# A change to a kernel

A Trainium2 kernel in raw Bass. Each change is traced through the code before it is run; then its result is given, and at the end why.

## The inputs

From the reference program:

~~~python
D_MODEL = 1024
BATCH = 1
SEQ = 512
DEPTH = 1
N_MEM = 256
POOL_WIDTH = D_MODEL
POOL_WINDOWS = (2, 4, 8, 16)
POOL_GROUPS = len(POOL_WINDOWS)
POOL_GROUP_DIM = POOL_WIDTH // POOL_GROUPS
LRU_WIDTH = D_MODEL
LRU_HEADS = 8
LRU_HEAD_DIM = LRU_WIDTH // LRU_HEADS
LRU_CONV = 4
LRU_C = 8.0
SCONV_WIDTH = D_MODEL
SCONV_K = 3
N_BRANCH = 3
SPLIT_POINTS = (POOL_WIDTH,
                POOL_WIDTH + LRU_WIDTH,
                POOL_WIDTH + LRU_WIDTH + SCONV_WIDTH,
                POOL_WIDTH + LRU_WIDTH + 2 * SCONV_WIDTH,
                POOL_WIDTH + LRU_WIDTH + 3 * SCONV_WIDTH)
IN_COLS = POOL_WIDTH + LRU_WIDTH + 3 * SCONV_WIDTH + N_BRANCH * D_MODEL
X_HEADS = 4
X_HEAD_DIM = D_MODEL // X_HEADS
D_FF = -(-8 * D_MODEL // (3 * 256)) * 256
ALPHA = (2 * DEPTH) ** 0.25
BETA = (8 * DEPTH) ** -0.25
LN_EPS = 1e-5
kernel_name = "hybrid_pool_rglru_shortconv_deepnorm"
~~~

The reference program's inputs, by name, type and shape:

~~~text
x: float32 [1, 512, 1024]
mem: float32 [1, 256, 1024]
w_in: float32 [1, 1024, 8192]
b_in: float32 [1, 8192]
pool_w: float32 [1, 4, 256, 256]
pool_scale: float32 [1, 1024]
lru_conv_w: float32 [1, 4, 1024]
lru_conv_b: float32 [1, 1024]
lru_w_r: float32 [1, 8, 128, 128]
lru_b_r: float32 [1, 1024]
lru_w_i: float32 [1, 8, 128, 128]
lru_b_i: float32 [1, 1024]
lru_lambda: float32 [1, 1024]
lru_w_out: float32 [1, 1024, 1024]
sconv_w: float32 [1, 3, 1024]
sconv_w_out: float32 [1, 1024, 1024]
w_mix_out: float32 [1, 1024, 1024]
xa_w_q: float32 [1, 1024, 1024]
xa_w_k: float32 [1, 1024, 1024]
xa_w_v: float32 [1, 1024, 1024]
xa_w_o: float32 [1, 1024, 1024]
ffn_w_gate: float32 [1, 1024, 2816]
ffn_w_up: float32 [1, 1024, 2816]
ffn_w_down: float32 [1, 2816, 1024]
ln_g: float32 [1, 3, 1024]
ln_b: float32 [1, 3, 1024]
~~~

## The kernel

This version passes the check below. Parts that the changes do not touch are left out, as marked.

~~~python
from contextlib import ExitStack
import concourse.bass as bass
from concourse import mybir
ALU = mybir.AluOpType
ACT = mybir.ActivationFunctionType
AX = mybir.AxisListType
F32 = mybir.dt.float32
F32R = mybir.dt.float32r
P = 128
SPLIT_SLOTS = 4
RAW_SLOTS = 2
LOOKAHEAD = SPLIT_SLOTS - 1
LN_EPS = 1e-5
POOL_WINDOWS = (2, 4, 8, 16)
POOL_PAD = max(POOL_WINDOWS)
LRU_TAPS = 4
SCONV_TAPS = 3
TINY = 2.0 ** -100
(B_POOL, B_LRU, B_B, B_C, B_H, B_GATE0, B_GATE1, B_GATE2, POOL_SCALE, LRU_W0, LRU_W1, LRU_W2, LRU_W3,
 LRU_B, RATE_R_B, RATE_I_B, LAMBDA, SC_W0, SC_W1, SC_W2, DECAY, DECAY_EXP) = range(22)
class Signal:
    def __init__(self, sem, credit=0):
        self.sem, self.credit = sem, credit
    def done(self, n):
        return n + (1 + self.credit)
def hybrid_layer(nc, x, mem, w_in, b_in, pool_w, pool_scale, lru_conv_w, lru_conv_b, lru_w_r, lru_b_r,
                 lru_w_i, lru_b_i, lru_lambda, lru_w_out, sconv_w, sconv_w_out, w_mix_out, xa_w_q,
                 xa_w_k, xa_w_v, xa_w_o, ffn_w_gate, ffn_w_up, ffn_w_down, ln_g, ln_b, out):
    _, SEQ, D = x.shape
    M = mem.shape[1]
    FF = ffn_w_gate.shape[2]
    DEPTH = w_in.shape[0]
    ALPHA = (2 * DEPTH) ** 0.25
    KT = D // P
    TT = SEQ // P
    MT = M // P
    HT = FF // P
    HEADS = 4
    HD = D // HEADS
    SCORE_SCALE = float(HD) ** -0.5
    GROUPS = len(POOL_WINDOWS)
    COLS = 2048 // KT
    HALF = D // 2
    assert DEPTH == 1 and SEQ == 512 and COLS == 256 and HD == 256 and D == 1024
    A_BODY, B_BODY, F_BODY, G_BODY = 12, 20, 4, 4
    A_ITERS, B_ITERS, F_ITERS = GROUPS, KT // 4, HT // 2
    HEAD_STEPS = 6
# ... lines 48 to 54 left out
    G_ITERS = (HT - 6) // G_BODY
    G_TAIL = HT - G_ITERS * G_BODY
    STEPS = G0 + HT
    S_UNIT = 3
    with ExitStack() as ctx:
        def sb(name, shape, dt=F32, where=ctx):
            return where.enter_context(nc.sbuf_tensor(name, shape, dt))
        def signal(name, credit=0):
            return Signal(ctx.enter_context(nc.semaphore(name)), credit)
# ... lines 64 to 73 left out
        cur = sb("cur", [P, DECAY_EXP + 1, 2])
# ... lines 75 to 83 left out
        neg_max = sb("neg_max", [P, TT])
        row_sum = sb("row_sum", [P, TT])
        inv_sum = sb("inv_sum", [P, TT])
        with ExitStack() as scope:
            lru_h = sb("lru_h", [P, KT, SEQ], F32R, scope)
            lru_l = sb("lru_l", [P, KT, SEQ], F32R, scope)
            cnv_h = sb("cnv_h", [P, KT, SEQ], F32R, scope)
            cnv_l = sb("cnv_l", [P, KT, SEQ], F32R, scope)
        with ExitStack() as scope:
            sb("branches", [P, 4 * KT - 2, SEQ], F32, scope)
            u1 = sb("u1", [P, POOL_PAD + SEQ], F32, scope)
        st_h = sb("st_h", [P, SPLIT_SLOTS, SEQ], F32R)
        st_l = sb("st_l", [P, SPLIT_SLOTS, SEQ], F32R)
        gb = sb("gb", [P, 2, D])
        xnat = sb("xnat", [P, TT, D])
        kT_h = sb("kT_h", [P, 2, M], F32R)
        kT_l = sb("kT_l", [P, 2, M], F32R)
        v_h = sb("v_h", [P, 2, MT, HD], F32R)
        v_l = sb("v_l", [P, 2, MT, HD], F32R)
        qT_h = sb("qT_h", [P, 2, SEQ], F32R)
        qT_l = sb("qT_l", [P, 2, SEQ], F32R)
# ... lines 105 to 107 left out
        with ExitStack() as scope:
            u = (sb("u", [P, POOL_PAD + SEQ], F32, scope)[:], u1[:])
            ws = (sb("ws", [P, SEQ], F32, scope)[:], act32[:, KT - 1, :])
            p_h = sb("p_h", [P, 2, SEQ], F32R, scope)
            p_l = sb("p_l", [P, 2, SEQ], F32R, scope)
            zl = sb("zl", [P, LRU_TAPS - 1 + SEQ], F32, scope)
            v = sb("v", [P, 2, SEQ], F32, scope)
            vr_h = sb("vr_h", [P, 2, SEQ], F32R, scope)
            vr_l = sb("vr_l", [P, 2, SEQ], F32R, scope)
            c = sb("c", [P, 2, SEQ], F32, scope)
            ch = sb("ch", [P, SCONV_TAPS - 1 + SEQ], F32, scope)
            o = sb("o", [P, 2, SEQ], F32, scope)
            rt = sb("rt", [P, SEQ], F32, scope)
            ae = sb("ae", [P, SEQ], F32, scope)
            sq = sb("sq", [P, SEQ], F32, scope)
            ig = sb("ig", [P, SEQ], F32, scope)
        with ExitStack() as scope:
            gates = sb("gates", [P, 3, 2, SEQ], F32, scope)
            memT_h = sb("memT_h", [P, KT, M], F32R, scope)
            memT_l = sb("memT_l", [P, KT, M], F32R, scope)
            mem_nat = sb("mem_nat", [P, MT, D], F32, scope)
            pT_h = sb("pT_h", [P, MT, SEQ], F32R, scope)
            pT_l = sb("pT_l", [P, MT, SEQ], F32R, scope)
        with ExitStack() as scope:
            rows = sb("rows", [P, 2, P], F32, scope)
            tok1 = sb("tok1", [P, POOL_PAD], F32, scope)
        hidden = sb("hidden", [P, HT, SEQ])
        ps = ctx.enter_context(nc.psum_tensor("ps", [P, 8, 512], F32))
        x_in = [ctx.enter_context(nc.semaphore(f"x_in{t}")) for t in range(TT)]
        rows_in = ctx.enter_context(nc.semaphore("rows_in"))
        first_in = ctx.enter_context(nc.semaphore("first_in"))
        raw_in = [ctx.enter_context(nc.semaphore(f"raw_in{n}")) for n in range(RAW_SLOTS)]
        small_in = ctx.enter_context(nc.semaphore("small_in"))
        mem_in = ctx.enter_context(nc.semaphore("mem_in"))
        res_in = ctx.enter_context(nc.semaphore("res_in"))
        gb_in = ctx.enter_context(nc.semaphore("gb_in"))
        stored = ctx.enter_context(nc.semaphore("stored"))
        consts = signal("consts")
        ident_set = signal("ident_set")
        iv_done = signal("iv_done", 2)
# ... lines 148 to 163 left out
        r_full = signal("r_full")
        i_full = signal("i_full", 2)
        t_full = signal("t_full")
        e_full = signal("e_full")
        sq_full = signal("sq_full")
# ... lines 169 to 192 left out
        lru_step = signal("lru_step", 1)
# ... lines 194 to 207 left out
        CONV, POOL, LRU, SCONV, OUT, LN = 3, 3, 8, 3, 3, 4
        def merge_at(pair, step, l):
            return pair * 10 + 2 * step + l
        def cols(w, first):
            return w[0].rearrange("(k p) n -> p k n", p=P)[:, :, bass.ds(first, COLS)]
        def k_rows(w, first):
            return w[0].rearrange("(k p) n -> p k n", p=P)[:, bass.ds(first, 2), :]
        LOADS = {"A": (0, 0, 3, 2), "B": (12, 8, 5, 5), "C": (22, 18, 0, 0), "D": (24, 20, 0, 0),
                 "E": (30, 26, 0, 0), "F": (32, 28, 1, 1), "G": (43, 39, 1, 1)}
        FIRST = {"A": A0, "B": B0, "C": C0, "D": D0, "E": E0, "F": F0, "G": G0}
        BODY = {"A": A_BODY, "B": B_BODY, "C": 0, "D": 0, "E": 0, "F": F_BODY, "G": G_BODY}
        def wait_raw(eng, phase, it, unit):
            per_body = BODY[phase] // 2
            if per_body and unit >= per_body:
                it, unit = it + 1, unit - per_body
            n = unit // 2 if not (phase == "A" and unit > S_UNIT) else (unit - unit % 2) // 2 - unit % 2
            before, each = LOADS[phase][unit % 2], LOADS[phase][2 + unit % 2]
            eng.wait_ge(raw_in[unit % 2], 16 * (it * each + (before + n + 1)))
        def step_no(phase, it, s):
            return it * BODY[phase] + (FIRST[phase] + s)
        def is_small(phase, s):
            return phase == "A" and s % A_BODY // 2 == S_UNIT
        def raw_part(phase, s):
            r, half = s // 2 % RAW_SLOTS, s % 2
            size = 512 if is_small(phase, s) else 1024
            return raw[:, r, half * size:(half + 1) * size], size
        block = ctx.enter_context(nc.Block())
        @block.sync
        def _(sp):
            def load(phase, it, unit, *copies, sem=None):
                sp.wait_ge(w_lo.sem, w_lo.done(step_no(phase, it, 2 * unit - 3)))
                for dst, src in copies:
                    sp.dma_start(dst, src).then_inc(sem or raw_in[unit % 2], 16)
            def slot(unit):
                return raw[:, unit % RAW_SLOTS, :]
            def col_slot(unit):
                return slot(unit).rearrange("p (k n) -> p k n", k=KT)
            def row_slot(unit):
                return slot(unit).rearrange("p (k n) -> p k n", k=2)
# ... lines 247 to 253 left out
            def rest_of_a(i, c0):
                load("A", i, 2, (col_slot(2), cols(w_in, c0 + 3 * D)))
                load_small(i)
                load("A", i, 4, (col_slot(4), cols(w_in, c0 + 4 * D)))
                load("A", i, 5, (col_slot(5), cols(w_in, c0 + 2 * D)))
            def load_small(i):
                small = slot(3)
                load("A", i, S_UNIT,
                     (small[:, 0:512].rearrange("p (k n) -> p k n", k=2),
                      pool_w[0].rearrange("g (k p) n -> p (g k) n", p=P)[:, bass.ds(i * 2, 2), :]),
                     (small[:, 512:768].rearrange("p (h n) -> p h n", h=2),
                      lru_w_r[0].rearrange("h p n -> p h n")[:, bass.ds(i * 2, 2), :]),
                     (small[:, 768:1024].rearrange("p (h n) -> p h n", h=2),
                      lru_w_i[0].rearrange("h p n -> p h n")[:, bass.ds(i * 2, 2), :]),
                     sem=small_in)
# ... lines 269 to 300 left out
        def _(pool):
            nc.gpsimd.memset(ident[:], 0.0).then_inc(ident_set.sem, 1)
            pool.wait_ge(ident_set.sem, ident_set.done(0))
            nc.gpsimd.affine_select(out=ident[:], in_=ident[:], compare_op=ALU.not_equal, fill=1.0, base=0,
# ... lines 305 to 307 left out
            def tiles(w):
                return w.rearrange("o (t p) -> (o t) p", p=P)
# ... lines 310 to 313 left out
                n = w.shape[0]
                pool.dma_start(rows[at % P:at % P + n, at // P, :], w).then_inc(rows_in, 16)
                at += n
            pool.sem_inc(iv_done.sem, iv_done.credit)
            with pool.Fori(0, A_ITERS) as i:
                for l in range(2):
                    j = i * 2 + l
                    pool.wait_ge(conv_step.sem, conv_step.done(j * CONV + 2))
                    pool.wait_ge(i_full.sem, i_full.done(j))
                    nc.gpsimd.tensor_tensor(ig[:], ig[:], v[:, l, :], ALU.mult).then_inc(iv_done.sem, 1)
            pool.wait_ge(lru_step.sem, lru_step.done(LRU * KT - 1))
            pool.wait_ge(out_step.sem, out_step.done(OUT * KT - 1))
            pool.dma_start(mem_nat[:], mem[0].rearrange("(t p) d -> p t d", p=P)).then_inc(mem_in, 16)
            for k in range(LOOKAHEAD):
                pool.wait_ge(st_hi.sem, st_hi.done(k))
                nc.gpsimd.tensor_tensor(st_l[:, k, :], act32[:, k, :], st_h[:, k, :].bitcast(F32),
                                        ALU.subtract).then_inc(st_lo.sem, 1)
            pool.wait_ge(weights_used.sem, weights_used.done(C0 - 1))
            pool.dma_start(xnat[:], x[0].rearrange("(t p) d -> p t d", p=P)).then_inc(res_in, 16)
# ... lines 333 to 338 left out
        def _(pe):
            def mm3(dst, st, st_lo_part, mv_, mv_lo_part, start, stop):
                nc.tensor.matmul(dst, st, mv_, start=start, stop=False)
                nc.tensor.matmul(dst, st, mv_lo_part, start=False, stop=False)
                return nc.tensor.matmul(dst, st_lo_part, mv_, start=False, stop=stop)
            def weights_ready(phase, it, s):
                pe.wait_ge(w_lo.sem, w_lo.done(step_no(phase, it, s)))
            def col_unit(phase, it, unit, bank, mh, ml, width=SEQ):
                for half in range(2):
                    s = 2 * unit + half
                    weights_ready(phase, it, s)
                    h_, l_ = (w[:, s % SPLIT_SLOTS, :].rearrange("p (k n) -> p k n", k=4) for w in (wh, wl))
                    for l in range(2):
                        for k in range(4):
                            last = mm3(ps[:, bank + l, 0:width],
                                       h_[:, k, l * P:(l + 1) * P], l_[:, k, l * P:(l + 1) * P],
                                       mh[:, 4 * half + k, :], ml[:, 4 * half + k, :],
                                       half == 0 and k == 0, half == 1 and k == 3)
                    last.then_inc(weights_used.sem, 1)
            def turn(src, tile, bank, width=4):
                for half in range(2):
                    for n in range(width):
                        k = 4 * half + n
                        last = nc.tensor.transpose(ps[:, bank + half, n * P:(n + 1) * P],
                                                   src[:, tile, k * P:(k + 1) * P], ident[:])
                    last.then_inc(xt_full.sem, 1)
# ... lines 365 to 374 left out
            with pe.Fori(0, A_ITERS) as i:
                j1 = i * 2 + 1
                pe.wait_ge(i_full.sem, i_full.done(i * 2 - 2))
                col_unit("A", i, 0, 0, xT_h, xT_l)
                pe.wait_ge(i_full.sem, i_full.done(i * 2 - 1))
                col_unit("A", i, 1, 2, xT_h, xT_l)
                pe.wait_ge(sconv_step.sem, sconv_step.done(i * (2 * SCONV) - SCONV))
# ... lines 382 to 405 left out
            with pe.Fori(0, B_ITERS) as i:
                pe.wait_ge(i_full.sem, i_full.done(KT - 2))
                pe.wait_ge(merge_step.sem, merge_step.done(i * 20 + (merge_at(-1, 1, 1))))
                col_unit("B", i, 0, 0, xT_h, xT_l)
                pe.wait_ge(i_full.sem, i_full.done(KT - 1))
                pe.wait_ge(merge_step.sem, merge_step.done(i * 20 + (merge_at(-1, 3, 1))))
                col_unit("B", i, 1, 2, xT_h, xT_l)
# ... lines 413 to 416 left out
                pe.wait_ge(gate_full.sem, gate_full.done(i * 12 - 1))
                pe.wait_ge(lru_step.sem, lru_step.done(LRU * KT - 1))
                col_unit("B", i, 3, 6, lru_h, lru_l)
                pe.wait_ge(gate_full.sem, gate_full.done(i * 12 + 1))
# ... lines 421 to 435 left out
            def accumulate(slot, bank, t, start, stop):
                for half in range(2):
                    last = mm3(ps[:, bank + half, :],
                               st_h[:, slot, t * P:(t + 1) * P], st_l[:, slot, t * P:(t + 1) * P],
                               wh[:, slot, half * HALF:(half + 1) * HALF], wl[:, slot, half * HALF:(half + 1) * HALF],
                               start, stop)
                return last
            def k_ready(phase, it, s, stage):
                weights_ready(phase, it, s)
                pe.wait_ge(st_lo.sem, st_lo.done(stage))
            def k_outer(phase, it, s, stage, start):
                k_ready(phase, it, s, stage)
                for t in range(TT):
                    last = accumulate(s % SPLIT_SLOTS, 2 * t, t, start, False)
                last.then_inc(weights_used.sem, 1)
            def last_four(phase, s0, stage0, t, bank):
                for n in range(4):
                    if t == 0:
                        k_ready(phase, 0, s0 + n, stage0 + n)
                    last = accumulate((s0 + n) % SPLIT_SLOTS, bank, t, False, n == 3)
                    if t == TT - 1:
                        last.then_inc(weights_used.sem, 1)
                if t < TT - 1:
                    last.then_inc(tok_full.sem, 1)
# ... lines 460 to 475 left out
            def turn_probs(h):
                pe.wait_ge(norm_step.sem, norm_step.done(5 * h + 4))
                for m in range(MT):
                    for t in range(TT):
                        last = nc.tensor.transpose(ps[:, 6 + m, t * P:(t + 1) * P],
                                                   probs[:, t, m * P:(m + 1) * P], ident[:])
                    last.then_inc(pT_full.sem, 1)
            def weigh_values(h):
                pe.wait_ge(pT_lo.sem, pT_lo.done(MT * h + 1))
                for d in range(2):
                    for m in range(MT):
                        last = mm3(ps[:, d, :], v_h[:, h % 2, m, d * P:(d + 1) * P], v_l[:, h % 2, m, d * P:(d + 1) * P],
                                   pT_h[:, m, :], pT_l[:, m, :], m == 0, m == MT - 1)
                    last.then_inc(pv_full.sem, 1)
# ... lines 490 to 538 left out
            def e_bank(t):
                return (2 * t + 2) % 8
# ... lines 541 to 561 left out
            def turn_x2(t, bank):
                pe.wait_ge(ln_step.sem, ln_step.done(LN * (TT + t) + 3))
                turn(xnat, t, bank)
# ... lines 565 to 608 left out
        def _(act):
            def split(phase, it, s):
                s += LOOKAHEAD
                act.wait_ge(weights_used.sem, weights_used.done(step_no(phase, it, s - SPLIT_SLOTS)))
                if is_small(phase, s):
                    act.wait_ge(small_in, 48 * (it + 1))
                elif s % 2 == 0:
                    wait_raw(act, phase, it, s // 2)
                src, size = raw_part(phase, s)
                nc.scalar.activation(wh[:, s % SPLIT_SLOTS, 0:size], src, ACT.Copy).then_inc(w_hi.sem, 1)
            def turned(first, t, bank, dst, width):
                for half in range(2):
                    act.wait_ge(xt_full.sem, xt_full.done(first + half))
                    nc.scalar.activation(dst[:, 4 * half:4 * half + 4, t * P:(t + 1) * P],
                                         ps[:, bank + half, :].rearrange("p (k q) -> p k q", k=4),
                                         ACT.Copy).then_inc(xt_hi.sem, 1)
            def stage(source_ready, src, n, slot):
                source_ready()
                nc.scalar.activation(st_h[:, slot, :], src, ACT.Copy).then_inc(st_hi.sem, 1)
            def stage_c(k):
                stage(lambda: act.wait_ge(merge_step.sem, merge_step.done(merge_at(k // 2, 4, k % 2))),
                      act32[:, k, :], k, k % SPLIT_SLOTS)
            def stage_e(k):
                stage(lambda: act.wait_ge(ot_full.sem, ot_full.done(k)), act32[:, k, :], k, k % SPLIT_SLOTS)
            def deviation(n, t, bank):
                tile = n * TT + t
                act.wait_ge(ln_step.sem, ln_step.done(LN * tile))
                nc.scalar.activation(ps[:, bank:bank + 2, :].rearrange("p b n -> p (b n)"), xnat[:, t, :],
                                     ACT.Square, bias=neg_mean[:, t:t + 1],
                                     accum_out=squares[:, t:t + 1]).then_inc(squares_done.sem, 1)
                act.wait_ge(squares_done.sem, squares_done.done(tile))
                nc.scalar.activation(dev[:, t:t + 1], squares[:, t:t + 1], ACT.Sqrt, scale=1.0 / D,
                                     bias=eps[:]).then_inc(dev_full.sem, 1)
            for s in (p_hi, i_full, gate_full, silu_full):
                act.sem_inc(s.sem, s.credit)
            for t in range(TT):
                turned(2 * t, t, 2 * t, xT_h, P)
                if t == 1:
                    act.wait_ge(first_in, 16)
                    nc.scalar.activation(wh[:, 0, :], raw[:, 0, 0:1024], ACT.Copy).then_inc(w_hi.sem, 1)
            wait_raw(act, "A", 0, 0)
            nc.scalar.activation(wh[:, 1, :], raw[:, 0, 1024:2048], ACT.Copy).then_inc(w_hi.sem, 1)
            split("A", 0, -1)
            act.wait_ge(soft_step.sem, soft_step.done(1))
            nc.scalar.activation(soft[:, 2, :], soft[:, 1, :], ACT.Exp).then_inc(soft_exp.sem, 1)
            def gate_chain(i, l):
                j = i * 2 + l
                act.wait_ge(weights_used.sem, weights_used.done(step_no("A", i, 7)))
                act.wait_ge(lru_step.sem, lru_step.done(j * LRU - 1))
                nc.scalar.activation(rt[:], ps[:, 2 * l, :], ACT.Sigmoid,
                                     bias=cur[:, RATE_R_B, l:l + 1]).then_inc(r_full.sem, 1)
                nc.scalar.activation(ig[:], ps[:, 2 * l + 1, :], ACT.Sigmoid,
                                     bias=cur[:, RATE_I_B, l:l + 1]).then_inc(i_full.sem, 1)
                act.wait_ge(r_full.sem, r_full.done(j))
                nc.scalar.activation(ae[:], rt[:], ACT.Exp, scale=cur[:, DECAY_EXP, l:l + 1]).then_inc(e_full.sem, 1)
                act.wait_ge(e_full.sem, e_full.done(j))
                nc.scalar.activation(rt[:], rt[:], ACT.Tanh, scale=cur[:, DECAY, l:l + 1]).then_inc(t_full.sem, 1)
                act.wait_ge(lru_step.sem, lru_step.done(j * LRU))
                nc.scalar.activation(sq[:], sq[:], ACT.Sqrt).then_inc(sq_full.sem, 1)
            split("A", 0, 0)
            with act.Fori(0, A_ITERS) as i:
                for s in range(A_BODY):
                    if s:
                        split("A", i, s)
                    if s in (2, 3):
                        l = s - 2
                        j = i * 2 + l
                        if l == 0:
# ... lines 677 to 679 left out
                        nc.scalar.activation(zl[:, LRU_TAPS - 1:], ps[:, l, :], ACT.Identity,
                                             bias=cur[:, B_LRU, l:l + 1]).then_inc(zl_full.sem, 1)
                        act.wait_ge(zl_full.sem, zl_full.done(j))
                        act.wait_ge(iv_done.sem, iv_done.done(j - 2))
                        nc.scalar.activation(v[:, l, :], zl[:, 0:SEQ], ACT.Identity,
                                             scale=cur[:, LRU_W0, l:l + 1],
                                             bias=cur[:, LRU_B, l:l + 1]).then_inc(v_tap0.sem, 1)
                    if s in (3, 4):
                        j = i * 2 + (s - 3)
                        act.wait_ge(conv_step.sem, conv_step.done(j * CONV + 2))
                        nc.scalar.activation(vr_h[:, s - 3, :], v[:, s - 3, :], ACT.Copy).then_inc(vr_hi.sem, 1)
                    if s == 4:
                        act.wait_ge(weights_used.sem, weights_used.done(step_no("A", i, 3)))
                        for l in range(2):
                            j = i * 2 + l
                            act.wait_ge(pool_step.sem, pool_step.done(j * POOL - 4))
                            nc.scalar.activation(u[l][:, POOL_PAD:], ps[:, 2 + l, :], ACT.Identity,
                                                 bias=cur[:, B_POOL, l:l + 1]).then_inc(u_full.sem, 1)
                        for l in range(2):
                            j = i * 2 + l
                            act.wait_ge(pool_step.sem, pool_step.done(j * POOL + 2))
                            nc.scalar.activation(p_h[:, l, :], ws[l], ACT.Copy).then_inc(p_hi.sem, 1)
                    if s in (6, 7):
                        l = s - 6
                        j = i * 2 + l
                        act.wait_ge(weights_used.sem, weights_used.done(step_no("A", i, 5)))
                        act.wait_ge(sconv_step.sem, sconv_step.done(j * SCONV - 2 * SCONV))
                        nc.scalar.activation(c[:, l, :], ps[:, 4 + l, :], ACT.Identity,
                                             bias=cur[:, B_C, l:l + 1]).then_inc(c_full.sem, 1)
                    if s in (8, 9):
                        gate_chain(i, s - 8)
                    if s in (10, 11):
                        l = s - 10
                        j = i * 2 + l
                        act.wait_ge(sconv_step.sem, sconv_step.done(j * SCONV))
                        act.wait_ge(out_step.sem, out_step.done(j * OUT - (2 * OUT - 2)))
                        nc.scalar.activation(o[:, l, :], ch[:, 0:SEQ], ACT.Identity,
                                             scale=cur[:, SC_W0, l:l + 1]).then_inc(o_tap0.sem, 1)
                split("A", i, A_BODY)
            with act.Fori(0, B_ITERS) as i:
                for s in range(B_BODY):
# ... lines 721 to 723 left out
                    if at in (2, 4, 6):
# ... lines 725 to 729 left out
                        for l in range(2):
                            nc.scalar.activation(gates[:, m, l, :], ps[:, (0, 2)[q] + 2 * m + l, :], ACT.Sigmoid,
                                                 bias=cur_b[:, m, 2 * q + l:2 * q + l + 1]).then_inc(gate_full.sem, 1)
                split("B", i, B_BODY)
            for k in range(LOOKAHEAD):
# ... lines 735 to 752 left out
            def exps(h):
                for t in range(TT):
                    act.wait_ge(max_step.sem, max_step.done(4 * h + 2 * (t // 2) + 1))
                    nc.scalar.activation(probs[:, t, :], ps[:, 6 + t // 2, t % 2 * M:(t % 2 + 1) * M], ACT.Exp,
                                         scale=SCORE_SCALE, bias=neg_max[:, t:t + 1],
                                         accum_out=row_sum[:, t:t + 1]).then_inc(exp_done.sem, 1)
            def probs_hi(h):
                for m in range(MT):
                    act.wait_ge(pT_full.sem, pT_full.done(MT * h + m))
                    nc.scalar.activation(pT_h[:, m, :], ps[:, 6 + m, :], ACT.Copy).then_inc(pT_hi.sem, 1)
# ... lines 763 to 805 left out
            def gate_and_up(i, first=0):
                for s in range(first, F_BODY):
                    split("F", i, s)
                    if s == 2:
                        act.wait_ge(weights_used.sem, weights_used.done(step_no("F", i, 1)))
                        act.wait_ge(h_full.sem, h_full.done(i * 2 - 1))
                        for l in range(2):
                            nc.scalar.activation(silu[:, l, :], ps[:, l, :], ACT.Silu).then_inc(silu_full.sem, 1)
# ... lines 814 to 831 left out
        def _(dve):
            def split(phase, it, s):
                s += LOOKAHEAD
                dve.wait_ge(w_hi.sem, w_hi.done(step_no(phase, it, s)))
                src, size = raw_part(phase, s)
                slot = s % SPLIT_SLOTS
                nc.vector.tensor_tensor(wl[:, slot, 0:size], src, wh[:, slot, 0:size].bitcast(F32),
                                        ALU.subtract).then_inc(w_lo.sem, 1)
            def turned(first, t, bank, dst_h, dst):
                for half in range(2):
                    part = (slice(None), slice(4 * half, 4 * half + 4), slice(t * P, (t + 1) * P))
                    dve.wait_ge(xt_hi.sem, xt_hi.done(first + half))
                    nc.vector.tensor_tensor(dst[part], ps[:, bank + half, :].rearrange("p (k q) -> p k q", k=4),
                                            dst_h[part].bitcast(F32), ALU.subtract).then_inc(xt_lo.sem, 1)
            def stage(src, n, slot):
                dve.wait_ge(st_hi.sem, st_hi.done(n))
                nc.vector.tensor_tensor(st_l[:, slot, :], src, st_h[:, slot, :].bitcast(F32),
                                        ALU.subtract).then_inc(st_lo.sem, 1)
            def layer_norm(n, t, bank):
# ... lines 851 to 869 left out
                nc.vector.scalar_tensor_tensor(out=scaled, in0=row, scalar=neg_mean[:, t:t + 1], in1=gb[:, 0, :],
                                               op0=ALU.add, op1=ALU.mult).then_inc(ln_step.sem, 1)
                dve.wait_ge(dev_full.sem, dev_full.done(tile))
                nc.vector.reciprocal(rstd[:, t:t + 1], dev[:, t:t + 1]).then_inc(ln_step.sem, 1)
                dve.wait_ge(ln_step.sem, ln_step.done(LN * tile + 2))
                nc.vector.scalar_tensor_tensor(out=row, in0=scaled, scalar=rstd[:, t:t + 1], in1=gb[:, 1, :],
                                               op0=ALU.mult, op1=ALU.add).then_inc(ln_step.sem, 1)
            for s in (w_lo, conv_step, pool_step, p_lo, lru_step, sconv_step, out_step, merge_step, h_full):
                dve.sem_inc(s.sem, s.credit)
# ... lines 879 to 884 left out
            for g, window in enumerate(POOL_WINDOWS):
                nc.vector.tensor_scalar(corr[:, g, :], tok1[:], float(window), 1.0, ALU.mult,
                                        ALU.max).then_inc(corr_step.sem, 1)
            for t in range(TT):
                turned(2 * t, t, 2 * t, xT_h, xT_l)
# ... lines 890 to 894 left out
            nc.vector.tensor_copy(par[:, 0:DECAY, :].rearrange("p r k -> p (r k)"),
                                  ps[:, 7, 0:DECAY * KT]).then_inc(par_done.sem, 1)
            dve.wait_ge(par_done.sem, par_done.done(0))
            n_soft = [0]
            def soft_op(ins):
                ins.then_inc(soft_step.sem, 1)
                dve.wait_ge(soft_step.sem, soft_step.done(n_soft[0]))
                n_soft[0] += 1
# ... lines 903 to 919 left out
            for l in range(2):
                nc.vector.memset(u[l][:, 0:POOL_PAD], 0.0).then_inc(pads.sem, 1)
            nc.vector.memset(zl[:, 0:LRU_TAPS - 1], 0.0).then_inc(pads.sem, 1)
            nc.vector.memset(ch[:, 0:SCONV_TAPS - 1], 0.0).then_inc(pads.sem, 1)
            dve.wait_ge(pads.sem, pads.done(4 + GROUPS))
            dve.wait_ge(corr_step.sem, corr_step.done(GROUPS))
            def conv_taps(i, l):
                j = i * 2 + l
                dve.wait_ge(v_tap0.sem, v_tap0.done(j))
                for k in range(1, LRU_TAPS):
                    if k > 1:
                        dve.wait_ge(conv_step.sem, conv_step.done(j * CONV + (k - 2)))
                    nc.vector.scalar_tensor_tensor(out=v[:, l, :], in0=zl[:, k:k + SEQ],
                                                   scalar=cur[:, LRU_W0 + k, l:l + 1], in1=v[:, l, :],
                                                   op0=ALU.mult, op1=ALU.add).then_inc(conv_step.sem, 1)
            def v_low(i, l):
                dve.wait_ge(vr_hi.sem, vr_hi.done(i * 2 + l))
                nc.vector.tensor_tensor(vr_l[:, l, :], v[:, l, :], vr_h[:, l, :].bitcast(F32),
                                        ALU.subtract).then_inc(vr_lo.sem, 1)
            def pool_tile(i, l):
                j = i * 2 + l
# ... lines 941 to 944 left out
                nc.vector.tensor_tensor_scan(ws[l], u[l][:, POOL_PAD:], lag, 0.0, ALU.add,
                                             ALU.subtract).then_inc(pool_step.sem, 1)
                dve.wait_ge(pool_step.sem, pool_step.done(j * POOL))
                nc.vector.tensor_tensor(ws[l][:, 0:POOL_PAD], ws[l][:, 0:POOL_PAD],
                                        corr[:, bass.ds(i, 1), :].rearrange("p g t -> p (g t)"),
                                        ALU.mult).then_inc(pool_step.sem, 1)
                dve.wait_ge(pool_step.sem, pool_step.done(j * POOL + 1))
                nc.vector.scalar_tensor_tensor(out=ws[l], in0=ws[l], scalar=inv_win[:, bass.ds(i, 1)],
                                               in1=u[l][:, POOL_PAD:], op0=ALU.mult,
                                               op1=ALU.subtract).then_inc(pool_step.sem, 1)
            def pool_low(i, l):
                dve.wait_ge(p_hi.sem, p_hi.done(i * 2 + l))
                nc.vector.tensor_tensor(p_l[:, l, :], ws[l], p_h[:, l, :].bitcast(F32),
                                        ALU.subtract).then_inc(p_lo.sem, 1)
            def lru_clamp(i, l):
                j = i * 2 + l
                dve.wait_ge(t_full.sem, t_full.done(j))
                nc.vector.tensor_scalar(sq[:], rt[:], TINY, None, ALU.max).then_inc(lru_step.sem, 1)
            def lru_rest(i, l):
                j = i * 2 + l
                def after(n):
                    dve.wait_ge(lru_step.sem, lru_step.done(j * LRU + n))
                nc.vector.scalar_tensor_tensor(out=rt[:], in0=ae[:], scalar=1.0, in1=rt[:], op0=ALU.add,
                                               op1=ALU.mult).then_inc(lru_step.sem, 1)
                after(1)
                nc.vector.tensor_scalar(rt[:], rt[:], -1.0, 1.0, ALU.mult, ALU.add).then_inc(lru_step.sem, 1)
                dve.wait_ge(sq_full.sem, sq_full.done(j))
                nc.vector.scalar_tensor_tensor(out=sq[:], in0=ae[:], scalar=1.0, in1=sq[:], op0=ALU.add,
                                               op1=ALU.mult).then_inc(lru_step.sem, 1)
                dve.wait_ge(iv_done.sem, iv_done.done(j))
                after(3)
                nc.vector.tensor_tensor(sq[:], sq[:], ig[:], ALU.mult).then_inc(lru_step.sem, 1)
                after(4)
                h = ae
                nc.vector.tensor_tensor_scan(h[:], rt[:], sq[:], 0.0, ALU.mult, ALU.add).then_inc(lru_step.sem, 1)
                after(5)
                hi, lo = (b[:, bass.ds(j, 1), :].rearrange("p k s -> p (k s)") for b in (lru_h, lru_l))
                nc.vector.tensor_scalar(hi, h[:], 1.0, None, ALU.mult).then_inc(lru_step.sem, 1)
                after(6)
                nc.vector.tensor_tensor(lo, h[:], hi.bitcast(F32), ALU.subtract).then_inc(lru_step.sem, 1)
            def sconv(i, l):
                j = i * 2 + l
                dve.wait_ge(weights_used.sem, weights_used.done(step_no("A", i, 9)))
                dve.wait_ge(c_full.sem, c_full.done(j))
                dve.wait_ge(sconv_step.sem, sconv_step.done(j * SCONV - 1))
                nc.vector.scalar_tensor_tensor(out=ch[:, SCONV_TAPS - 1:], in0=ps[:, 4 + l, :],
                                               scalar=cur[:, B_H, l:l + 1], in1=c[:, l, :], op0=ALU.add,
                                               op1=ALU.mult).then_inc(sconv_step.sem, 1)
                dve.wait_ge(o_tap0.sem, o_tap0.done(j))
                for k in range(1, SCONV_TAPS):
                    if k > 1:
                        dve.wait_ge(sconv_step.sem, sconv_step.done(j * SCONV + (k - 1)))
                    nc.vector.scalar_tensor_tensor(out=o[:, l, :], in0=ch[:, k:k + SEQ],
                                                   scalar=cur[:, SC_W0 + k, l:l + 1], in1=o[:, l, :],
                                                   op0=ALU.mult, op1=ALU.add).then_inc(sconv_step.sem, 1)
            def conv_out(i, l):
                j = i * 2 + l
                if l == 0:
                    dve.wait_ge(weights_used.sem, weights_used.done(step_no("A", i, 11)))
                dve.wait_ge(sconv_step.sem, sconv_step.done(j * SCONV + 2))
                nc.vector.scalar_tensor_tensor(out=o[:, l, :], in0=ps[:, 6 + l, :], scalar=cur[:, B_B, l:l + 1],
                                               in1=o[:, l, :], op0=ALU.add, op1=ALU.mult).then_inc(out_step.sem, 1)
                hi, lo = (b[:, bass.ds(j, 1), :].rearrange("p k s -> p (k s)") for b in (cnv_h, cnv_l))
                dve.wait_ge(out_step.sem, out_step.done(j * OUT))
                nc.vector.tensor_scalar(hi, o[:, l, :], 1.0, None, ALU.mult).then_inc(out_step.sem, 1)
                dve.wait_ge(out_step.sem, out_step.done(j * OUT + 1))
                nc.vector.tensor_tensor(lo, o[:, l, :], hi.bitcast(F32), ALU.subtract).then_inc(out_step.sem, 1)
            split("A", 0, 0)
            with dve.Fori(0, A_ITERS) as i:
# ... lines 1014 to 1017 left out
                for s in range(A_BODY):
# ... lines 1019 to 1029 left out
                        for l in range(2):
                            pool_low(i, l)
                    if s == 7:
                        for l in range(2):
                            if l == 0:
                                dve.wait_ge(weights_used.sem, weights_used.done(step_no("A", i, 6)))
                            nc.vector.tensor_scalar(
                                act32[:, bass.ds(i * 2 + l, 1), :].rearrange("p k s -> p (k s)"),
                                ps[:, 6 + l, :], cur[:, POOL_SCALE, l:l + 1], None, ALU.mult).then_inc(ypool.sem, 1)
                    if s == 8:
                        lru_clamp(i, 0)
                    if s == 9:
                        lru_rest(i, 0)
                        lru_clamp(i, 1)
                    if s == 10:
                        lru_rest(i, 1)
                        sconv(i, 0)
                    if s == 11:
                        sconv(i, 1)
                split("A", i, A_BODY)
                for l in range(2):
                    conv_out(i, l)
            with dve.Fori(0, B_ITERS) as i:
                nc.vector.tensor_scalar(cur_b[:], par[:, B_GATE0:B_GATE2 + 1, bass.ds(i * 4, 4)], 1.0, None,
                                        ALU.mult).then_inc(cur_b_set.sem, 1)
# ... lines 1055 to 1110 left out
            def maxima(h):
                for b in range(2):
                    dve.wait_ge(scores_full.sem, scores_full.done(2 * h + b))
                    nc.vector.tensor_reduce(row_max[:, 2 * b:2 * b + 2],
                                            ps[:, 6 + b, :].rearrange("p (t m) -> p t m", t=2),
                                            AX.X, ALU.max).then_inc(max_step.sem, 1)
                    dve.wait_ge(max_step.sem, max_step.done(4 * h + 2 * b))
                    nc.vector.tensor_scalar(neg_max[:, 2 * b:2 * b + 2], row_max[:, 2 * b:2 * b + 2],
                                            -SCORE_SCALE, None, ALU.mult).then_inc(max_step.sem, 1)
            def normalise(h):
                dve.wait_ge(exp_done.sem, exp_done.done(TT * h + TT - 1))
                nc.vector.reciprocal(inv_sum[:], row_sum[:]).then_inc(norm_step.sem, 1)
                dve.wait_ge(norm_step.sem, norm_step.done(5 * h))
                for t in range(TT):
                    nc.vector.tensor_scalar(probs[:, t, :], probs[:, t, :], inv_sum[:, t:t + 1], None,
                                            ALU.mult).then_inc(norm_step.sem, 1)
            def probs_low(h):
                for m in range(MT):
                    dve.wait_ge(pT_hi.sem, pT_hi.done(MT * h + m))
                    nc.vector.tensor_tensor(pT_l[:, m, :], ps[:, 6 + m, :], pT_h[:, m, :].bitcast(F32),
                                            ALU.subtract).then_inc(pT_lo.sem, 1)
            def weighed(h):
                for d in range(2):
                    dve.wait_ge(pv_full.sem, pv_full.done(2 * h + d))
                    nc.vector.tensor_copy(act32[:, 2 * h + d, :], ps[:, d, :]).then_inc(ot_full.sem, 1)
            for h in range(HEADS):
                base = HEAD_STEPS * h
                for s in range(HEAD_STEPS):
                    if h or s:
                        split("D", 0, base + s)
                    if s == 2:
                        for d in range(2):
                            dve.wait_ge(kT_hi.sem, kT_hi.done(2 * h + d))
                            nc.vector.tensor_tensor(kT_l[:, d, :], ps[:, d, 0:M], kT_h[:, d, :].bitcast(F32),
                                                    ALU.subtract).then_inc(kT_lo.sem, 1)
                    if s == 4:
                        for m in range(MT):
# ... lines 1148 to 1187 left out
            def gate_and_up(i, first=0, stages=0):
                for s in range(first, F_BODY):
                    split("F", i, s)
                for k in range(stages):
                    stage(hidden[:, k, :], 2 * KT + k, k)
                dve.wait_ge(weights_used.sem, weights_used.done(step_no("F", i, 3)))
                for l in range(2):
                    dve.wait_ge(silu_full.sem, silu_full.done(i * 2 + l))
                    nc.vector.tensor_tensor(hidden[:, bass.ds(i * 2 + l, 1), :].rearrange("p k s -> p (k s)"),
                                            silu[:, l, :], ps[:, 2 + l, :], ALU.mult).then_inc(h_full.sem, 1)
# ... lines 1198 to 1213 left out
_INS = ["x", "mem", "w_in", "b_in", "pool_w", "pool_scale", "lru_conv_w", "lru_conv_b", "lru_w_r", "lru_b_r",
        "lru_w_i", "lru_b_i", "lru_lambda", "lru_w_out", "sconv_w", "sconv_w_out", "w_mix_out", "xa_w_q",
        "xa_w_k", "xa_w_v", "xa_w_o", "ffn_w_gate", "ffn_w_up", "ffn_w_down", "ln_g", "ln_b"]
def kernel(**inputs):
# ... lines 1218 to 1222 left out
    for name in _INS:
        a = np.ascontiguousarray(inputs[name])
        arrays[f"in_{name}"] = a
        args.append(nc.dram_tensor(f"in_{name}", a.shape, mybir.dt.from_np(a.dtype), kind="ExternalInput").ap())
    out = nc.dram_tensor("out", arrays["in_x"].shape, F32, kind="ExternalOutput").ap()
# ... lines 1228 to 1230 left out
~~~

## The check

Each version is built for the chip and then run in the instruction-level simulator with its race detector on. The run must end, and the outputs must be finite and agree with the reference within bounds. A version can fail by a data race, a semaphore race, a deadlock, NaN or inf, wrong values, a read of memory that it has not written, or a refusal by the build. The simulator fills memory that was never written with NaN and refuses most reads of bytes that still belong to an earlier tile.

## Change 1, to the kernel above

~~~diff
--- before.py
+++ after.py
@@ -90,8 +90,12 @@
             cnv_h = sb("cnv_h", [P, KT, SEQ], F32R, scope)
             cnv_l = sb("cnv_l", [P, KT, SEQ], F32R, scope)
         with ExitStack() as scope:
-            sb("branches", [P, 4 * KT - 2, SEQ], F32, scope)
+            sb("lru_first", [P, KT - 2, SEQ], F32, scope)
             u1 = sb("u1", [P, POOL_PAD + SEQ], F32, scope)
+            sb("lru_rest", [P, 2 * KT * SEQ - SEQ * (KT - 2) - POOL_PAD - SEQ + (KT - 2) * SEQ], F32, scope)
+            ra1 = sb("ra1", [P, 2, SEQ], F32, scope)
+            sb("cnv_first", [P, KT - 2, SEQ], F32, scope)
+            si1 = sb("si1", [P, 2, SEQ], F32, scope)
         st_h = sb("st_h", [P, SPLIT_SLOTS, SEQ], F32R)
         st_l = sb("st_l", [P, SPLIT_SLOTS, SEQ], F32R)
         gb = sb("gb", [P, 2, D])
@@ -117,10 +121,10 @@
             c = sb("c", [P, 2, SEQ], F32, scope)
             ch = sb("ch", [P, SCONV_TAPS - 1 + SEQ], F32, scope)
             o = sb("o", [P, 2, SEQ], F32, scope)
-            rt = sb("rt", [P, SEQ], F32, scope)
-            ae = sb("ae", [P, SEQ], F32, scope)
-            sq = sb("sq", [P, SEQ], F32, scope)
-            ig = sb("ig", [P, SEQ], F32, scope)
+            rt = (sb("rt", [P, SEQ], F32, scope)[:], ra1[:, 0, :])
+            ae = (sb("ae", [P, SEQ], F32, scope)[:], ra1[:, 1, :])
+            sq = (sb("sq", [P, SEQ], F32, scope)[:], si1[:, 0, :])
+            ig = (sb("ig", [P, SEQ], F32, scope)[:], si1[:, 1, :])
         with ExitStack() as scope:
             gates = sb("gates", [P, 3, 2, SEQ], F32, scope)
             memT_h = sb("memT_h", [P, KT, M], F32R, scope)
@@ -320,7 +324,7 @@
                     j = i * 2 + l
                     pool.wait_ge(conv_step.sem, conv_step.done(j * CONV + 2))
                     pool.wait_ge(i_full.sem, i_full.done(j))
-                    nc.gpsimd.tensor_tensor(ig[:], ig[:], v[:, l, :], ALU.mult).then_inc(iv_done.sem, 1)
+                    nc.gpsimd.tensor_tensor(ig[l], ig[l], v[:, l, :], ALU.mult).then_inc(iv_done.sem, 1)
             pool.wait_ge(lru_step.sem, lru_step.done(LRU * KT - 1))
             pool.wait_ge(out_step.sem, out_step.done(OUT * KT - 1))
             pool.dma_start(mem_nat[:], mem[0].rearrange("(t p) d -> p t d", p=P)).then_inc(mem_in, 16)
@@ -651,20 +655,25 @@
             split("A", 0, -1)
             act.wait_ge(soft_step.sem, soft_step.done(1))
             nc.scalar.activation(soft[:, 2, :], soft[:, 1, :], ACT.Exp).then_inc(soft_exp.sem, 1)
-            def gate_chain(i, l):
-                j = i * 2 + l
+            def gate_chains(i):
                 act.wait_ge(weights_used.sem, weights_used.done(step_no("A", i, 7)))
-                act.wait_ge(lru_step.sem, lru_step.done(j * LRU - 1))
-                nc.scalar.activation(rt[:], ps[:, 2 * l, :], ACT.Sigmoid,
-                                     bias=cur[:, RATE_R_B, l:l + 1]).then_inc(r_full.sem, 1)
-                nc.scalar.activation(ig[:], ps[:, 2 * l + 1, :], ACT.Sigmoid,
-                                     bias=cur[:, RATE_I_B, l:l + 1]).then_inc(i_full.sem, 1)
-                act.wait_ge(r_full.sem, r_full.done(j))
-                nc.scalar.activation(ae[:], rt[:], ACT.Exp, scale=cur[:, DECAY_EXP, l:l + 1]).then_inc(e_full.sem, 1)
-                act.wait_ge(e_full.sem, e_full.done(j))
-                nc.scalar.activation(rt[:], rt[:], ACT.Tanh, scale=cur[:, DECAY, l:l + 1]).then_inc(t_full.sem, 1)
-                act.wait_ge(lru_step.sem, lru_step.done(j * LRU))
-                nc.scalar.activation(sq[:], sq[:], ACT.Sqrt).then_inc(sq_full.sem, 1)
+                act.wait_ge(lru_step.sem, lru_step.done(i * (2 * LRU) - 1))
+                for l in range(2):
+                    nc.scalar.activation(rt[l], ps[:, 2 * l, :], ACT.Sigmoid,
+                                         bias=cur[:, RATE_R_B, l:l + 1]).then_inc(r_full.sem, 1)
+                    nc.scalar.activation(ig[l], ps[:, 2 * l + 1, :], ACT.Sigmoid,
+                                         bias=cur[:, RATE_I_B, l:l + 1]).then_inc(i_full.sem, 1)
+                for l in range(2):
+                    act.wait_ge(r_full.sem, r_full.done(i * 2 + l))
+                    nc.scalar.activation(ae[l], rt[l], ACT.Exp,
+                                         scale=cur[:, DECAY_EXP, l:l + 1]).then_inc(e_full.sem, 1)
+                for l in range(2):
+                    act.wait_ge(e_full.sem, e_full.done(i * 2 + l))
+                    nc.scalar.activation(rt[l], rt[l], ACT.Tanh,
+                                         scale=cur[:, DECAY, l:l + 1]).then_inc(t_full.sem, 1)
+                for l in range(2):
+                    act.wait_ge(lru_step.sem, lru_step.done(i * (2 * LRU) + l))
+                    nc.scalar.activation(sq[l], sq[l], ACT.Sqrt).then_inc(sq_full.sem, 1)
             split("A", 0, 0)
             with act.Fori(0, A_ITERS) as i:
                 for s in range(A_BODY):
@@ -706,8 +715,8 @@
                         act.wait_ge(sconv_step.sem, sconv_step.done(j * SCONV - 2 * SCONV))
                         nc.scalar.activation(c[:, l, :], ps[:, 4 + l, :], ACT.Identity,
                                              bias=cur[:, B_C, l:l + 1]).then_inc(c_full.sem, 1)
-                    if s in (8, 9):
-                        gate_chain(i, s - 8)
+                    if s == 8:
+                        gate_chains(i)
                     if s in (10, 11):
                         l = s - 10
                         j = i * 2 + l
@@ -956,32 +965,39 @@
                 dve.wait_ge(p_hi.sem, p_hi.done(i * 2 + l))
                 nc.vector.tensor_tensor(p_l[:, l, :], ws[l], p_h[:, l, :].bitcast(F32),
                                         ALU.subtract).then_inc(p_lo.sem, 1)
-            def lru_clamp(i, l):
-                j = i * 2 + l
-                dve.wait_ge(t_full.sem, t_full.done(j))
-                nc.vector.tensor_scalar(sq[:], rt[:], TINY, None, ALU.max).then_inc(lru_step.sem, 1)
-            def lru_rest(i, l):
-                j = i * 2 + l
-                def after(n):
-                    dve.wait_ge(lru_step.sem, lru_step.done(j * LRU + n))
-                nc.vector.scalar_tensor_tensor(out=rt[:], in0=ae[:], scalar=1.0, in1=rt[:], op0=ALU.add,
-                                               op1=ALU.mult).then_inc(lru_step.sem, 1)
-                after(1)
-                nc.vector.tensor_scalar(rt[:], rt[:], -1.0, 1.0, ALU.mult, ALU.add).then_inc(lru_step.sem, 1)
-                dve.wait_ge(sq_full.sem, sq_full.done(j))
-                nc.vector.scalar_tensor_tensor(out=sq[:], in0=ae[:], scalar=1.0, in1=sq[:], op0=ALU.add,
-                                               op1=ALU.mult).then_inc(lru_step.sem, 1)
-                dve.wait_ge(iv_done.sem, iv_done.done(j))
-                after(3)
-                nc.vector.tensor_tensor(sq[:], sq[:], ig[:], ALU.mult).then_inc(lru_step.sem, 1)
-                after(4)
+            def lru(i):
+                def after(n, l):
+                    dve.wait_ge(lru_step.sem, lru_step.done(i * (2 * LRU) + (2 * n + l)))
+                for l in range(2):
+                    dve.wait_ge(t_full.sem, t_full.done(i * 2 + l))
+                    nc.vector.tensor_scalar(sq[l], rt[l], TINY, None, ALU.max).then_inc(lru_step.sem, 1)
+                for l in range(2):
+                    nc.vector.scalar_tensor_tensor(out=rt[l], in0=ae[l], scalar=1.0, in1=rt[l], op0=ALU.add,
+                                                   op1=ALU.mult).then_inc(lru_step.sem, 1)
+                for l in range(2):
+                    after(1, l)
+                    nc.vector.tensor_scalar(rt[l], rt[l], -1.0, 1.0, ALU.mult, ALU.add).then_inc(lru_step.sem, 1)
+                for l in range(2):
+                    dve.wait_ge(sq_full.sem, sq_full.done(i * 2 + l))
+                    nc.vector.scalar_tensor_tensor(out=sq[l], in0=ae[l], scalar=1.0, in1=sq[l], op0=ALU.add,
+                                                   op1=ALU.mult).then_inc(lru_step.sem, 1)
+                for l in range(2):
+                    dve.wait_ge(iv_done.sem, iv_done.done(i * 2 + l))
+                    after(3, l)
+                    nc.vector.tensor_tensor(sq[l], sq[l], ig[l], ALU.mult).then_inc(lru_step.sem, 1)
                 h = ae
-                nc.vector.tensor_tensor_scan(h[:], rt[:], sq[:], 0.0, ALU.mult, ALU.add).then_inc(lru_step.sem, 1)
-                after(5)
-                hi, lo = (b[:, bass.ds(j, 1), :].rearrange("p k s -> p (k s)") for b in (lru_h, lru_l))
-                nc.vector.tensor_scalar(hi, h[:], 1.0, None, ALU.mult).then_inc(lru_step.sem, 1)
-                after(6)
-                nc.vector.tensor_tensor(lo, h[:], hi.bitcast(F32), ALU.subtract).then_inc(lru_step.sem, 1)
+                for l in range(2):
+                    after(4, l)
+                    nc.vector.tensor_tensor_scan(h[l], rt[l], sq[l], 0.0, ALU.mult,
+                                                 ALU.add).then_inc(lru_step.sem, 1)
+                hi, lo = ([b[:, bass.ds(i * 2 + l, 1), :].rearrange("p k s -> p (k s)") for l in range(2)]
+                          for b in (lru_h, lru_l))
+                for l in range(2):
+                    after(5, l)
+                    nc.vector.tensor_scalar(hi[l], h[l], 1.0, None, ALU.mult).then_inc(lru_step.sem, 1)
+                for l in range(2):
+                    after(6, l)
+                    nc.vector.tensor_tensor(lo[l], h[l], hi[l].bitcast(F32), ALU.subtract).then_inc(lru_step.sem, 1)
             def sconv(i, l):
                 j = i * 2 + l
                 dve.wait_ge(weights_used.sem, weights_used.done(step_no("A", i, 9)))
@@ -1036,13 +1052,9 @@
                             nc.vector.tensor_scalar(
                                 act32[:, bass.ds(i * 2 + l, 1), :].rearrange("p k s -> p (k s)"),
                                 ps[:, 6 + l, :], cur[:, POOL_SCALE, l:l + 1], None, ALU.mult).then_inc(ypool.sem, 1)
-                    if s == 8:
-                        lru_clamp(i, 0)
                     if s == 9:
-                        lru_rest(i, 0)
-                        lru_clamp(i, 1)
+                        lru(i)
                     if s == 10:
-                        lru_rest(i, 1)
                         sconv(i, 0)
                     if s == 11:
                         sconv(i, 1)
~~~

### Trace

1. Hunks in order.
 - Overlay scope: `branches` is replaced by `lru_first`, a moved `u1`, `lru_rest`, `ra1`, `cnv_first`, `si1`. Sizes and SBUF offsets change.
 - `rt`, `ae`, `sq`, `ig` become pairs. Element 1 lies in `ra1` or `si1`.
 - Pool: the multiply uses `ig[l]`.
 - ACT: `gate_chain(i, l)` becomes `gate_chains(i)`, function by function over both tiles. It touches PSUM banks 0 to 3 and r_full, i_full, e_full, t_full, sq_full, lru_step.
 - ACT loop: one call at s == 8 instead of calls at 8 and 9.
 - DVE: `lru_clamp` and `lru_rest` become `lru(i)`, with interleaved lru_step numbering.
 - DVE loop: the clamp at s == 8 is gone; `lru(i)` runs whole at s == 9; s == 10 keeps only `sconv(i, 0)`.

2. Layout, in fp32 elements per partition from the start of `lru_h`. The four buffers take 4096 each: lru_h 0, lru_l 4096, cnv_h 8192, cnv_l 12288, end 16384. The new scope gives lru_first 0..3071 and u1 (16 + 512 = 528) 3072..3599. `lru_rest` is 8192 - 3072 - 16 - 512 + 3072 = 7664, so 3600..11263. Then ra1 is 11264..12287, cnv_first 12288..15359 and si1 15360..16383. The end is exactly 16384, so the four-buffer footprint is not exceeded. ra1 is cnv_h tiles 6 and 7, si1 is cnv_l tiles 6 and 7, and u1 is lru_h tile 6 plus 16 elements of tile 7.

3. Does moved `u1` meet `lru_h` writes? `hi` in `lru(i)` writes tiles 2i and 2i+1, so tiles 6 and 7 only at i = 3. At i = 3, ACT's `p_h` copy waits `pool_step.done(j * POOL + 2)`, and `pool_low` waits `p_hi.done(i * 2 + l)` before s == 9. The printed u1 reads are therefore finished before `hi[0]` writes. The pads memset is closed by `pads.done(4 + GROUPS)`. `pool_tile` is partly left out; its printed reads close this way.

4. Do `ra1` and `si1` meet `cnv_h`/`cnv_l` writes? `conv_out` writes tiles 6 and 7 only at i = 3. Before that, `sconv` waits on sconv_step values raised by DVE instructions issued after `lru(3)`, and `conv_out` waits on out_step. Pool's read of `ig[1]` is closed by `iv_done.done(i * 2 + l)` inside `lru`. The spare tiles are free until then.

5. Numbering of lru_step: eight instructions over two tiles give 16 per body. Stage n of tile l is i * 16 + 2n + l. The order clamp, (1+a)t, 1-…, sq, times ig, scan, hi, lo matches n = 0..7, and `after(1)`, `after(3)`, `after(4)`, `after(5)`, `after(6)` each name the right producer. ACT's sqrt wait `done(i * (2 * LRU) + l)` names clamp l. At i = 0, `done(-1)` = 1 is met by the credit of 1. The final `done(LRU * KT - 1)` still equals the 64th increment. The numbers themselves hold.

6. Tile-wise writes and reads: ACT writes `rt[l]` and `ig[l]`, then `ae[l]` after `r_full`, then tanh into `rt[l]` after `e_full`. DVE waits `t_full` before the clamp, so `rt` and `ae` are written first. All four are fp32 SBUF operands, and Pool's operands are in SBUF, which the Trainium skill allows. On DVE the clamp reads `rt[0]`, and stage 1 overwrites `rt[0]` with no wait on `lru_step` between them; the only wait there is `t_full` for tile 1. The clamp precedes on the same queue, and the Trainium skill calls VectorE strict FIFO; whether the race detector asks for more stays open. It matters only if execution reaches stage 1.

7. Is the clamp reached while ACT waits for its sqrt? ACT's body is:
 `if s: split("A", i, s)`
 `if s == 8: gate_chains(i)`
 At s == 8 ACT issues split 8, then gate_chains, whose third wait kind is `act.wait_ge(lru_step.sem, lru_step.done(i * (2 * LRU) + l))`. Only after both sqrts does it come to s == 9 and `split("A", i, 9)`.
 The DVE clamp is now inside `if s == 9: lru(i)`. DVE's split for step s has `dve.wait_ge(w_hi.sem, w_hi.done(step_no(phase, it, s)))` after `s += LOOKAHEAD`, so the argument 9 means step 12.

8. The values for i = 0. Before the loop ACT raises w_hi for steps 0, 1 (two explicit copies), 2 (`split("A", 0, -1)`) and 3 (`split("A", 0, 0)`). Splits 1 to 8 add steps 4 to 11, so w_hi stands at 12. The credit list on ACT is `(p_hi, i_full, gate_full, silu_full)`, without w_hi. ACT now waits lru_step >= done(0) = 0 + 1 + 1 = 2, and lru_step holds only its credit, 1.
 DVE at the split for 9 waits w_hi >= done(12) = 13. The 13th increment is ACT's split 9, queued behind the sqrt. DVE's clamp, which would raise lru_step to 2, is queued behind that split.

9. Does DVE's split for 9 stand before `lru(i)`? The DVE lines just after `for s in range(A_BODY):` are left out. The printed frame is `split("A", 0, 0)` before the loop and `split("A", i, A_BODY)` after it, as on ACT, so steps 1 to 11 are split inside the body. No split is printed between the ypool block and `if s == 11`; the body split must be above, in the left-out part. A split deferred to a later s is unlikely. The cycle therefore follows from the frame, subject to that one left-out line.

10. Could another engine release either side? The only printed increments of lru_step are in `lru` plus the DVE credit. Those of w_hi are ACT's splits and the explicit copies. PE and Pool raise neither. The earlier kernel avoided this: clamp 0 stood at DVE s == 8, behind split 8 only, and clamp 1 stood at s == 9, paired with ACT's chain at s == 9 after its own split 9. Removing the s == 8 clamp while ACT's whole chain moved to s == 8 breaks that pairing.

11. Weighing: the layout and the lru_step counts close. The `rt[0]` overwrite in step 6 lies after the clamp, which is never executed. First met on every schedule is the first body at s == 8/9: ACT holds at lru_step >= 2 and DVE holds at w_hi >= 13, each behind the other. The forecast is a hang, with the left-out split line as the main uncertainty.

Verdict before the run: it deadlocks (chance of passing: 6 in 100).

### Result

The version deadlocked.

~~~text
DeadlockException: Deadlock detected!
simulate(): machine quiescent with 46 timeline(s) still parked — deadlock:
  core 0 I-3571: parked on SemWait { wait: SyncWait { sync_type: semaphore, id: 161, ant_name: Some("lru_step"), wait_mode: sem_ge_reg, wait_value: None, wait_reg: Some("Activation_tmp_3568") }, receive_overhead_ns: 8 }
  core 0 I-363: parked on SemWait { wait: SyncWait { sync_type: semaphore, id: 156, ant_name: Some("conv_step"), wait_mode: sem_ge_reg, wait_value: None, wait_reg: Some("Pool_tmp_359") }, receive_overhead_ns: 8 }
  core 0 I-4481: parked on SemWait { wait: SyncWait { sync_type: semaphore, id: 123, ant_name: Some("w_hi"), wait_mode: sem_ge_reg, wait_value: None, wait_reg: Some("DVE_tmp_4478") }, receive_overhead_ns: 7 }
  core 0 I-457: parked on SemWait { wait: SyncWait { sync_type: semaphore, id: 148, ant_name: Some("w_lo"), wait_mode: sem_ge_reg, wait_value: None, wait_reg: Some("PE_tmp_454") }, receive_overhead_ns: 29 }
[cut]
~~~

## Trying a fix

Steps 7 and 8 found it: ACT is parked on `lru_step` before its split 9, DVE on `w_hi` before clamp 0. Both clamps must precede DVE's split 9. That placement also orders step 6's clamp reads before stage 1 overwrites `rt`, through the sqrt waits and `w_hi`.

~~~diff
--- before.py
+++ after.py
@@ -966,10 +966,11 @@
                 nc.vector.tensor_tensor(p_l[:, l, :], ws[l], p_h[:, l, :].bitcast(F32),
                                         ALU.subtract).then_inc(p_lo.sem, 1)
-            def lru(i):
+            def lru_clamps(i):
+                for l in range(2):
+                    dve.wait_ge(t_full.sem, t_full.done(i * 2 + l))
+                    nc.vector.tensor_scalar(sq[l], rt[l], TINY, None, ALU.max).then_inc(lru_step.sem, 1)
+            def lru_rest(i):
                 def after(n, l):
                     dve.wait_ge(lru_step.sem, lru_step.done(i * (2 * LRU) + (2 * n + l)))
-                for l in range(2):
-                    dve.wait_ge(t_full.sem, t_full.done(i * 2 + l))
-                    nc.vector.tensor_scalar(sq[l], rt[l], TINY, None, ALU.max).then_inc(lru_step.sem, 1)
                 for l in range(2):
                     nc.vector.scalar_tensor_tensor(out=rt[l], in0=ae[l], scalar=1.0, in1=rt[l], op0=ALU.add,
@@ -1053,6 +1054,8 @@
                                 act32[:, bass.ds(i * 2 + l, 1), :].rearrange("p k s -> p (k s)"),
                                 ps[:, 6 + l, :], cur[:, POOL_SCALE, l:l + 1], None, ALU.mult).then_inc(ypool.sem, 1)
+                    if s == 8:
+                        lru_clamps(i)
                     if s == 9:
-                        lru(i)
+                        lru_rest(i)
                     if s == 10:
                         sconv(i, 0)
~~~

At s == 8 ACT supplies both `t_full` counts before its sqrt waits, so the clamps can run and ACT can reach split 9. The count of 16 increments per body and their order stay. DVE's likely split 9 then waits for `w_hi` raised after both sqrts, which closes the `rt` overwrite. The remaining risk is the new overlay: `lo[1]` reads `ae[1]` in the bytes that `conv_out` later fills, ordered through later DVE completions. That risk is modest. Chance of passing: 85 in 100.

The patched version passed the check.

The pass confirms that the cycle is gone and that the new overlay raises no complaint; the patched version was not run on a chip. The patch cures the fault and keeps the batching, but DVE now waits for both `t_full` counts ahead of its split 9. "Both clamps must precede" holds only while ACT's chain stands at s == 8; `gate_chains(i)` after ACT's split 9 is another place, untested. DVE's split 9 lies in left-out lines.

## Why change 1 failed

The rule comes from the code: a queue stops at a wait, so two queues must not each hold, behind such a wait, the increment that the other needs. Before the change clamp 0 stood at s == 8, and ACT reached split 9 before clamp 1 was needed. A chip would hang too, since the Trainium skill's page Debugging Trainium Hangs lists unsatisfiable waits as a cause; not run.

The trace in hindsight. Steps 7 and 8 decided it, with the right values 2 and 13.

Step 7 is false in "third wait kind": the sqrt wait is the fifth wait statement of `gate_chains`, and `lru_step` was already waited on second, after weights_used.

Step 4 is false where sconv "waits on sconv_step values raised by DVE instructions issued after `lru(3)`" covers every wait: `sconv(3, 0)` first waits `done(17)`, the 18th increment, raised in body 2. The later waits do follow.

Step 9 rested on left-out lines; DVE parked on w_hi supports it.

Step 6's open `rt[0]` overwrite is likely ordered in the patched version by DVE's split 9, which stands in left-out lines. The pass shows that the check asked for no more.

To carry over. When a change batches one engine's chain into an earlier step of an interleaved loop, check that each instruction it waits on from the other engine stands before that engine's next wait on the first engine's later work.
